# HGRN2 chunked recurrence and gated short convolution, merged and projected

A Trainium2 kernel in Tile, and a series of changes to it. Each change is traced through the code, then its result is given.

The kernel normalizes and transposes `x`, applies the adaptive shift and scale, and keeps the result as `hi` and `lo` tiles `h_hi` and `h_lo` in the 64-slot pool `big`. For each of eight head and channel tiles, `head` runs the chunked gated recurrence and `conv_tile` the causal convolution, with TensorE projections into PSUM, VectorE and ScalarE arithmetic in the pool `tmp`, and results stored to the DRAM tiles `y_scr`. A loop over 32 column tiles then computes the merge gates into `g_scr`, accumulates the residual gate in `gacc`, and reloads the first sequence half of eight `y_scr` tiles, with the other eight following it. The last phase takes each half of the sequence through the two up projections, the `w_o` product, the output norm and the residual sum. Tile derives every semaphore from the tiles that instructions read and write, and a slot is reused only after all accessors of its earlier tile.

## The reference

~~~python
import jax, jax.numpy as jnp
from jax import lax
import numpy as np
D_MODEL = 2048
BATCH = 1
SEQ = 1024
DEPTH = 1
CHUNK = 64
EPS = 1e-6
D_A = D_MODEL // 2
A_HEADS = 8
A_DK = D_A // A_HEADS
A_DV = D_A // A_HEADS
D_B = D_MODEL // 2
CONV_W = 3
N_BRANCH = 2
IN_SIZES = (D_A, D_A, D_A, D_A, D_B, D_B, D_B, D_B)
IN_COLS = sum(IN_SIZES)
kernel_name = "hgrn2_shortconv_gated_hybrid"
def rms_norm(x, gain):
    xf = x.astype(jnp.float32)
    y = xf * lax.rsqrt(jnp.mean(xf * xf, axis=-1, keepdims=True) + EPS)
    return (y * gain.astype(jnp.float32)).astype(x.dtype)
def hgrn2_chunkwise(q, log_f, k, v):
    bsz, s, h, dk = q.shape
    dv = v.shape[-1]
    n = s // CHUNK
    q, log_f, k = (t.reshape(bsz, n, CHUNK, h, dk) for t in (q, log_f, k))
    v = v.reshape(bsz, n, CHUNK, h, dv)
    b = jnp.cumsum(log_f, axis=2)
    b_mid = b[:, :, CHUNK // 2 - 1:CHUNK // 2]
    b_last = b[:, :, CHUNK - 1:]
    q_rel = q * jnp.exp(b - b_mid)
    k_rel = k * jnp.exp(b_mid - b)
    scores = jnp.einsum('bnthd,bnshd->bnhts', q_rel, k_rel)
    causal = jnp.tril(jnp.ones((CHUNK, CHUNK), dtype=bool))
    scores = jnp.where(causal, scores, 0.0)
    o_intra = jnp.einsum('bnhts,bnshv->bnthv', scores, v)
    d_state = jnp.einsum('bnshd,bnshv->bnhdv', k * jnp.exp(b_last - b), v)
    decay = jnp.exp(b_last[:, :, 0])
    def step(state, inp):
        ds_c, dec_c = inp
        return dec_c[..., None] * state + ds_c, state
    state0 = jnp.zeros((bsz, h, dk, dv), jnp.float32)
    _, state_before = lax.scan(step, state0, (jnp.moveaxis(d_state, 1, 0), jnp.moveaxis(decay, 1, 0)))
    state_before = jnp.moveaxis(state_before, 0, 1)
    o_inter = jnp.einsum('bnthd,bnhdv->bnthv', q * jnp.exp(b), state_before)
    return (o_intra + o_inter).reshape(bsz, s, h, dv)
def causal_depthwise_conv(u, w, bias):
    s = u.shape[1]
    up = jnp.pad(u, ((0, 0), (CONV_W - 1, 0), (0, 0)))
    y = bias
    for j in range(CONV_W):
        y = y + w[j] * up[:, j:j + s]
    return y
def setup_inputs(seed: int = 0) -> dict:
    key = jax.random.key(seed)
    ks = jax.random.split(key, 16)
    f32 = jnp.float32
    nrm = lambda k, shape, scale: (jax.random.normal(k, shape, f32) * scale)
    return {
        "x": nrm(ks[0], (BATCH, SEQ, D_MODEL), 1.0),
        "c": nrm(ks[1], (BATCH, D_MODEL), 1.0),
        "w_ada": nrm(ks[2], (DEPTH, D_MODEL, 3 * D_MODEL), D_MODEL ** -0.5),
        "b_ada": nrm(ks[3], (DEPTH, 3 * D_MODEL), 0.02),
        "g_pre": 1.0 + nrm(ks[4], (DEPTH, D_MODEL), 0.02),
        "w_in": nrm(ks[5], (DEPTH, D_MODEL, IN_COLS), D_MODEL ** -0.5),
        "lb_logits": nrm(ks[6], (DEPTH + 1, D_A), 0.1),
        "g_head_a": 1.0 + nrm(ks[7], (DEPTH, A_DV), 0.02),
        "conv_w": nrm(ks[8], (DEPTH, CONV_W, D_B), CONV_W ** -0.5),
        "conv_b": nrm(ks[9], (DEPTH, D_B), 0.02),
        "w_up_a": nrm(ks[10], (DEPTH, D_A, D_MODEL), D_A ** -0.5),
        "w_up_b": nrm(ks[11], (DEPTH, D_B, D_MODEL), D_B ** -0.5),
        "w_merge": nrm(ks[12], (DEPTH, D_MODEL, N_BRANCH * D_MODEL), D_MODEL ** -0.5),
        "b_merge": nrm(ks[13], (DEPTH, N_BRANCH * D_MODEL), 0.02),
        "w_o": nrm(ks[14], (DEPTH, D_MODEL, D_MODEL), D_MODEL ** -0.5),
        "g_post": 1.0 + nrm(ks[15], (DEPTH, D_MODEL), 0.02),
    }
def reference(x, c, w_ada, b_ada, g_pre, w_in, lb_logits, g_head_a, conv_w, conv_b,
              w_up_a, w_up_b, w_merge, b_merge, w_o, g_post):
    bsz, s, _ = x.shape
    split_at = [int(v) for v in np.cumsum(IN_SIZES)[:-1]]
    lb_all = jnp.cumsum(jax.nn.softmax(lb_logits.astype(jnp.float32), axis=0), axis=0)
    c_act = jax.nn.silu(c)
    for l in range(DEPTH):
        mod = jnp.einsum('bd,de->be', c_act, w_ada[l]) + b_ada[l]
        shift, scale, gate = (m[:, None, :] for m in jnp.split(mod, 3, axis=-1))
        h = rms_norm(x, g_pre[l]) * (1.0 + scale) + shift
        proj = jnp.einsum('bsd,de->bse', h, w_in[l])
        q_a, f_a, i_a, z_a, gate_bb, gate_cc, v_b, z_b = jnp.split(proj, split_at, axis=-1)
        lb = lb_all[l]
        f = lb + (1.0 - lb) * jax.nn.sigmoid(f_a.astype(jnp.float32))
        log_f = jnp.log(f)
        k_a = 1.0 - f
        heads = lambda t: t.reshape(bsz, s, A_HEADS, -1)
        o_a = hgrn2_chunkwise(heads(q_a.astype(jnp.float32)), heads(log_f), heads(k_a),
                              heads(i_a.astype(jnp.float32)))
        o_a = rms_norm(o_a, g_head_a[l]).reshape(bsz, s, D_A).astype(x.dtype)
        y_a = o_a * jax.nn.silu(z_a)
        conv_out = causal_depthwise_conv(gate_cc * v_b, conv_w[l], conv_b[l])
        y_b = gate_bb * conv_out * jax.nn.silu(z_b)
        p_a = jnp.einsum('bse,ed->bsd', y_a, w_up_a[l])
        p_b = jnp.einsum('bse,ed->bsd', y_b, w_up_b[l])
        merge = jax.nn.sigmoid(jnp.einsum('bsd,de->bse', h, w_merge[l]) + b_merge[l])
        m_a, m_b = jnp.split(merge, N_BRANCH, axis=-1)
        out = jnp.einsum('bsd,de->bse', m_a * p_a + m_b * p_b, w_o[l])
        x = x + gate * rms_norm(out, g_post[l])
    return x
_drawn_inputs = setup_inputs
def setup_inputs(seed=0):
    import zlib
    import numpy as np
    out = dict(_drawn_inputs(seed))
    spreads = {}
    factors = {'g_pre': 3.018,
     'lb_logits': 3.998,
     'g_head_a': 64.0,
     'conv_b': 37.842,
     'b_merge': 8.0,
     'g_post': 14.766}
    for name, (base, spread) in spreads.items():
        noise = np.random.default_rng([zlib.crc32(name.encode()), seed]).standard_normal(out[name].shape)
        drawn = base * np.exp(spread * noise) if base else spread * noise
        out[name] = __import__('jax').numpy.asarray(drawn.astype(out[name].dtype))
    for name, factor in factors.items():
        out[name] = (out[name] * factor).astype(out[name].dtype)
    return out
~~~

## The kernel

This version passes the check below.

~~~python
from contextlib import ExitStack
import concourse.bass as bass
import concourse.tile as tile
from concourse import mybir
from concourse.masks import make_identity
from concourse._compat import with_exitstack
F32 = mybir.dt.float32
F32R = mybir.dt.float32
U8 = mybir.dt.uint8
AF = mybir.ActivationFunctionType
ALU = mybir.AluOpType
AX = mybir.AxisListType
P = 128
S = 1024
D = 2048
KT = D // P
HS = 512
NH = 8
CH = 64
EPS = 1e-6
@with_exitstack
def tile_hgrn2_shortconv_block(
    ctx: ExitStack,
    tc: tile.TileContext,
    x, c, w_ada, b_ada, g_pre, w_in, lb_logits, g_head_a, conv_w, conv_b,
    w_up_a, w_up_b, w_merge, b_merge, w_o, g_post, out,
):
    nc = tc.nc
    mult, add, sub = ALU.mult, ALU.add, ALU.subtract
    x = x[0]
    out = out[0]
    w_ada_v = w_ada[0].rearrange("(k p) (t e) -> p k t e", p=P, t=3)
    w_in_v = w_in[0].rearrange("(k p) e -> p k e", p=P)
    w_merge_v = w_merge[0].rearrange("(k p) e -> p k e", p=P)
    w_up_a_v = w_up_a[0].rearrange("(k p) e -> p k e", p=P)
    w_up_b_v = w_up_b[0].rearrange("(k p) e -> p k e", p=P)
    w_o_v = w_o[0].rearrange("(k p) e -> p k e", p=P)
    const = ctx.enter_context(tc.tile_pool(name="const", bufs=1))
    big = ctx.enter_context(tc.tile_pool(name="big", bufs=64))
    wst = ctx.enter_context(tc.tile_pool(name="wst", bufs=4))
    dram = ctx.enter_context(tc.tile_pool(name="dram", bufs=1, space=bass.MemoryType.DRAM))
    psum = ctx.enter_context(tc.tile_pool(name="psum", bufs=4, space=bass.MemoryType.PSUM))
    y_scr = [dram.tile([P, S], F32, name=f"y_scr{i}") for i in range(16)]
    g_scr = [dram.tile([P, S], F32, name=f"g_scr{i}") for i in range(32)]
    def ps(tag, name):
        return psum.tile([P, HS], F32, tag=tag, name=name)
    def bigt(dt, name):
        return big.tile([P, HS], dt, tag="big", name=name)
    ident = const.tile([P, P], F32, name="ident")
    make_identity(nc, ident)
    ones = const.tile([P, P], F32, name="ones")
    nc.vector.memset(ones, 1.0)
    scan_m = const.tile([P, HS], F32, name="scan_m")
    nc.vector.memset(scan_m, 1.0)
    nc.vector.memset(scan_m.rearrange("p (c t) -> p c t", t=CH)[:, :, 0:1], 0.0)
    eps_t = const.tile([P, 1], F32, name="eps_t")
    nc.vector.memset(eps_t, EPS)
    cmask_f = const.tile([P, P], F32, name="cmask_f")
    nc.gpsimd.memset(cmask_f, 1.0)
    nc.gpsimd.affine_select(
        out=cmask_f, in_=cmask_f, pattern=[[1, P]], compare_op=ALU.is_ge,
        fill=0.0, base=0, channel_multiplier=-1,
    )
    nc.gpsimd.memset(cmask_f[0:CH, CH:P], 0.0)
    cmask = const.tile([P, 4, P], U8, name="cmask")
    for j in range(4):
        nc.vector.tensor_copy(out=cmask[:, j, :], in_=cmask_f)
    sc_buf = [const.tile([P, 4, P], F32, name=f"sc_buf{i}") for i in range(2)]
    for t in sc_buf:
        nc.gpsimd.memset(t, 0.0)
    rows_a = const.tile([96, P], F32, name="rows_a")
    rows_b = const.tile([49, P], F32, name="rows_b")
    b_rows = b_ada[0].rearrange("(n p) -> n p", p=P)
    nc.sync.dma_start(out=rows_a[0:16], in_=c[0].rearrange("(n p) -> n p", p=P))
    nc.scalar.dma_start(out=rows_a[16:32], in_=g_pre[0].rearrange("(n p) -> n p", p=P))
    nc.scalar.dma_start(out=rows_a[32:64], in_=b_rows[0:32])
    nc.scalar.dma_start(out=rows_a[64:96], in_=b_merge[0].rearrange("(n p) -> n p", p=P))
    nc.scalar.dma_start(out=rows_b[0:24], in_=conv_w[0].rearrange("j (n p) -> (j n) p", p=P))
    nc.scalar.dma_start(out=rows_b[24:32], in_=conv_b[0].rearrange("(n p) -> n p", p=P))
    nc.scalar.dma_start(out=rows_b[32:48], in_=lb_logits.rearrange("r (n p) -> (r n) p", p=P))
    nc.scalar.dma_start(out=rows_b[48:49], in_=g_head_a)
    cols = const.tile([P, 96 + 49], F32, name="cols")
    pc = ps("aux", "pc")
    nc.tensor.transpose(out=pc[:, 0:96], in_=rows_a, identity=ident[0:96, 0:96])
    nc.tensor.transpose(out=pc[:, 96:145], in_=rows_b, identity=ident[0:49, 0:49])
    nc.vector.tensor_copy(out=cols, in_=pc[:, 0:145])
    gpre_c = cols[:, 16:32]
    bshift_c = cols[:, 32:48]
    bscale_c = cols[:, 48:64]
    bm_c = cols[:, 64:96]
    cw_c = cols[:, 96:120]
    cb_c = cols[:, 120:128]
    gh_c = cols[:, 144:145]
    c_act = const.tile([P, 16], F32, name="c_act")
    nc.scalar.activation(out=c_act, in_=cols[:, 0:16], func=AF.Sigmoid)
    nc.vector.tensor_mul(out=c_act, in0=c_act, in1=cols[:, 0:16])
    lbt = const.tile([P, 6, 8], F32, name="lbt")
    l0, l1 = cols[:, 128:136], cols[:, 136:144]
    nc.vector.tensor_max(lbt[:, 0, :], l0, l1)
    nc.vector.tensor_sub(lbt[:, 1, :], l0, lbt[:, 0, :])
    nc.vector.tensor_sub(lbt[:, 2, :], l1, lbt[:, 0, :])
    nc.scalar.activation(out=lbt[:, 1:3, :], in_=lbt[:, 1:3, :], func=AF.Exp)
    nc.vector.tensor_add(lbt[:, 3, :], lbt[:, 1, :], lbt[:, 2, :])
    nc.vector.reciprocal(out=lbt[:, 3, :], in_=lbt[:, 3, :])
    nc.vector.tensor_mul(lbt[:, 4, :], lbt[:, 1, :], lbt[:, 3, :])
    nc.vector.tensor_scalar(out=lbt[:, 5, :], in0=lbt[:, 4, :], scalar1=-1.0, scalar2=1.0, op0=mult, op1=add)
    noml = const.tile([P, 8], F32, name="noml")
    nc.vector.tensor_scalar(out=noml, in0=lbt[:, 5, :], scalar1=-1.0, scalar2=None, op0=mult)
    lb_c, oml_c = lbt[:, 4, :], lbt[:, 5, :]
    def load_w(view, k0, e0, eng=None):
        raw = wst.tile([P, 4, P], F32, tag="raw", name="w_raw")
        (eng or nc.sync).dma_start(out=raw, in_=view[:, k0:k0 + 4, e0:e0 + P])
        hi = wst.tile([P, 4, P], F32R, tag="whi", name="w_hi")
        nc.scalar.copy(out=hi, in_=raw)
        lo = wst.tile([P, 4, P], F32R, tag="wlo", name="w_lo")
        nc.vector.tensor_sub(out=lo, in0=raw, in1=hi.bitcast(F32))
        return hi, lo
    def load_w_rows(view, k, e0):
        raw = wst.tile([P, HS], F32, tag="raw", name="w_raw")
        nc.sync.dma_start(out=raw, in_=view[:, k, e0:e0 + HS])
        hi = wst.tile([P, HS], F32R, tag="whi", name="w_hi")
        nc.scalar.copy(out=hi, in_=raw)
        lo = wst.tile([P, HS], F32R, tag="wlo", name="w_lo")
        nc.vector.tensor_sub(out=lo, in0=raw, in1=hi.bitcast(F32))
        return hi, lo
    def mm3(o, ah, al, bh, bl, first, last):
        nc.tensor.matmul(o, ah, bh, start=first, stop=last)
    h_hi = [[None, None] for _ in range(KT)]
    h_lo = [[None, None] for _ in range(KT)]
    xT = [[None, None] for _ in range(KT)]
    with tc.tile_pool(name="start", bufs=2) as sp:
        ss = const.tile([P, 8, 4], F32, name="ss")
        rr = const.tile([P, 8], F32, name="rr")
        for hf in range(2):
            xt = []
            for st in range(4):
                si = hf * 4 + st
                row = []
                for q in range(4):
                    t = bigt(F32, f"x_{si}_{q}")
                    nc.sync.dma_start(out=t, in_=x[si * P:(si + 1) * P, q * HS:(q + 1) * HS])
                    junk = sp.tile([P, HS], F32, tag="junk", name="junk")
                    nc.scalar.activation(out=junk, in_=t, func=AF.Square, accum_out=ss[:, si, q:q + 1])
                    row.append(t)
                nc.vector.tensor_reduce(out=rr[:, si:si + 1], in_=ss[:, si, :], axis=AX.X, op=add)
                nc.scalar.activation(out=rr[:, si:si + 1], in_=rr[:, si:si + 1], func=AF.Sqrt, scale=1.0 / D, bias=eps_t)
                nc.vector.reciprocal(out=rr[:, si:si + 1], in_=rr[:, si:si + 1])
                for q in range(4):
                    nc.vector.tensor_scalar(out=row[q], in0=row[q], scalar1=rr[:, si:si + 1], scalar2=None, op0=mult)
                xt.append(row)
            for k in range(KT):
                p = ps("aux", "px")
                for st in range(4):
                    nc.tensor.transpose(out=p[:, st * P:(st + 1) * P], in_=xt[st][k // 4][:, (k % 4) * P:(k % 4 + 1) * P], identity=ident)
                t = bigt(F32, f"xT_{k}_{hf}")
                if k % 2:
                    nc.vector.tensor_copy(out=t, in_=p)
                else:
                    nc.scalar.copy(out=t, in_=p)
                xT[k][hf] = t
        a_c = const.tile([P, 16], F32, name="a_c")
        sh_c = const.tile([P, 16], F32, name="sh_c")
        G = 2
        gps = [[ps("mm", f"g{g}_{hf}") for hf in range(2)] for g in range(G)]
        gcol = [0, 1024]
        gw = None
        for j in range(8):
            acc = sp.tile([P, 2, 256], F32, tag="acc", name="acc")
            for kq in range(4):
                raw = sp.tile([P, 4, 2, 256], F32, tag="araw", name="araw", bufs=2)
                for kk in range(4):
                    nc.sync.dma_start(out=raw[:, kk], in_=w_ada_v[:, kq * 4 + kk, 0:2, j * 256:(j + 1) * 256])
                for kk in range(4):
                    k = kq * 4 + kk
                    if k == 0:
                        nc.vector.tensor_scalar(out=acc, in0=raw[:, kk], scalar1=c_act[:, k:k + 1], scalar2=None, op0=mult)
                    else:
                        nc.vector.scalar_tensor_tensor(out=acc, in0=raw[:, kk], scalar=c_act[:, k:k + 1], in1=acc, op0=mult, op1=add)
            if j % 2 == 0:
                gw = [load_w(w_in_v, j * 2, gcol[g]) for g in range(G)]
            pa = ps("aux", "pa")
            for t in range(2):
                for b in range(2):
                    nc.tensor.matmul(pa[:, t * 2 + b:t * 2 + b + 1], acc[:, t, b * P:(b + 1) * P], ones[:, 0:1],
                                     start=(t == 0 and b == 0), stop=(t == 1 and b == 1), skip_group_check=True)
            k2 = slice(2 * j, 2 * j + 2)
            nc.vector.tensor_add(out=sh_c[:, k2], in0=pa[:, 0:2], in1=bshift_c[:, k2])
            nc.vector.tensor_add(out=a_c[:, k2], in0=pa[:, 2:4], in1=bscale_c[:, k2])
            nc.vector.scalar_tensor_tensor(out=a_c[:, k2], in0=a_c[:, k2], scalar=1.0, in1=gpre_c[:, k2], op0=add, op1=mult)
            for k in (2 * j, 2 * j + 1):
                for hf in range(2):
                    h32 = sp.tile([P, HS], F32, tag="h32", name="h32")
                    nc.scalar.activation(out=h32, in_=xT[k][hf], func=AF.Identity, scale=a_c[:, k:k + 1], bias=sh_c[:, k:k + 1])
                    hi = bigt(F32R, f"hh_{k}_{hf}")
                    nc.scalar.copy(out=hi, in_=h32)
                    lo = bigt(F32R, f"hl_{k}_{hf}")
                    nc.vector.tensor_sub(out=lo, in0=h32, in1=hi.bitcast(F32))
                    h_hi[k][hf], h_lo[k][hf] = hi, lo
                for g in range(G):
                    for hf in range(2):
                        mm3(gps[g][hf], gw[g][0][:, k % 4], gw[g][1][:, k % 4], h_hi[k][hf], h_lo[k][hf], k == 0, k == KT - 1)
    def etile(view, e0):
        pt = [ps("mm", "pt0"), ps("mm", "pt1")]
        for kq in range(4):
            wh, wl = load_w(view, kq * 4, e0)
            for kk in range(4):
                k = kq * 4 + kk
                for hf in range(2):
                    mm3(pt[hf], wh[:, kk], wl[:, kk], h_hi[k][hf], h_lo[k][hf], k == 0, k == KT - 1)
        return pt
    tmp = tc.tile_pool(name="tmp", bufs=2)
    tp = tmp.__enter__()
    def tt(tag, name, bufs=None):
        return tp.tile([P, HS], F32, tag=tag, name=name, bufs=bufs or 2)
    def silu_from(pz, nm):
        sg = tt("m", nm + "_sg", 4)
        nc.scalar.activation(out=sg, in_=pz, func=AF.Sigmoid)
        zs = tt("m", nm, 4)
        nc.vector.tensor_mul(out=zs, in0=pz, in1=sg)
        return zs
    s_prev = [None]
    def head(hd):
        e = hd * P
        if hd == 0:
            pq, pf = gps
        else:
            pf = etile(w_in_v, 1024 + e)
        st = []
        for hf in range(2):
            sig = tt("k", "sig")
            nc.scalar.activation(out=sig, in_=pf[hf], func=AF.Sigmoid)
            st.append(sig)
        hs = []
        for hf in range(2):
            sig = st[hf]
            lf = tt("lf", "lf", 1)
            nc.scalar.activation(out=lf, in_=sig, func=AF.Ln, scale=oml_c[:, hd:hd + 1], bias=lb_c[:, hd:hd + 1])
            kk = sig
            nc.vector.tensor_scalar(out=kk, in0=sig, scalar1=noml[:, hd:hd + 1], scalar2=oml_c[:, hd:hd + 1], op0=mult, op1=add)
            b = tt("b", "b")
            nc.vector.tensor_tensor_scan(out=b, data0=scan_m, data1=lf, initial=0.0, op0=mult, op1=add)
            b3 = b.rearrange("p (c t) -> p c t", t=CH)
            e2 = tt("e2", "e2")
            e3 = tt("e3", "e3")
            nc.vector.tensor_sub(out=e2.rearrange("p (c t) -> p c t", t=CH), in0=b3,
                                 in1=b3[:, :, CH // 2 - 1:CH // 2].to_broadcast([P, HS // CH, CH]))
            nc.vector.tensor_sub(out=e3.rearrange("p (c t) -> p c t", t=CH),
                                 in0=b3[:, :, CH - 1:CH].to_broadcast([P, HS // CH, CH]), in1=b3)
            e1 = tt("e1", "e1")
            nc.scalar.activation(out=e1, in_=e2, func=AF.Exp)
            nc.scalar.activation(out=e2, in_=e2, func=AF.Exp, scale=-1.0)
            nc.scalar.activation(out=e3, in_=e3, func=AF.Exp)
            nc.scalar.activation(out=b, in_=b, func=AF.Exp)
            dec = tp.tile([P, HS // CH, 1], F32, tag="dec", name="dec")
            nc.vector.tensor_copy(out=dec, in_=b3[:, :, CH - 1:CH])
            nc.vector.tensor_mul(out=e2, in0=e2, in1=kk)
            nc.vector.tensor_mul(out=e3, in0=e3, in1=kk)
            pk = ps("aux", "pk")
            for j in range(4):
                nc.tensor.transpose(out=pk[:, j * P:(j + 1) * P], in_=e3[:, j * P:(j + 1) * P], identity=ident)
            ken = tt("ken", "ken")
            nc.scalar.copy(out=ken, in_=pk)
            hs.append((e1, e2, b, ken, dec))
        if hd != 0:
            pq = etile(w_in_v, e)
        for hf in range(2):
            e1, e2, eb, ken, dec = hs[hf]
            nc.vector.tensor_mul(out=e1, in0=e1, in1=pq[hf])
            nc.vector.tensor_mul(out=eb, in0=eb, in1=pq[hf])
        pi = etile(w_in_v, 2048 + e)
        vn = []
        for hf in range(2):
            vT = tt("m", "vT", 4)
            nc.scalar.copy(out=vT, in_=pi[hf])
            pv = ps("aux", "pv")
            for j in range(4):
                nc.tensor.transpose(out=pv[:, j * P:(j + 1) * P], in_=vT[:, j * P:(j + 1) * P], identity=ident)
            v = tt("vn", "vn")
            nc.vector.tensor_copy(out=v, in_=pv)
            vn.append(v)
        os = []
        for hf in range(2):
            e1, e2, eb, ken, dec = hs[hf]
            v = vn[hf]
            psc = ps("aux", "psc")
            for j in range(4):
                js = slice(j * P, (j + 1) * P)
                nc.tensor.matmul(psc[:, js], e2[:, js], e1[:, js], start=(j == 0), stop=(j == 3), skip_group_check=True)
            sc = sc_buf[hf]
            nc.vector.copy_predicated(out=sc.rearrange("p a b -> p (a b)"), mask=cmask.rearrange("p a b -> p (a b)"), data=psc)
            stt = tp.tile([P, 9, P], F32, tag="st", name="st")
            pd = [ps("aux", "pd0"), ps("aux", "pd1")]
            for ch in range(8):
                blk, o = ch // 2, (ch % 2) * CH
                nc.tensor.matmul(pd[ch % 2][:, blk * P:(blk + 1) * P], ken[o:o + CH, blk * P:(blk + 1) * P],
                                 v[o:o + CH, blk * P:(blk + 1) * P], start=(blk == 0), stop=(blk == 3), skip_group_check=True)
            for ch in range(8):
                blk = ch // 2
                dsc = pd[ch % 2][:, blk * P:(blk + 1) * P]
                if hf == 0 and ch == 0:
                    nc.vector.tensor_copy(out=stt[:, 1, :], in_=dsc)
                    continue
                prev = stt[:, ch, :] if ch > 0 else s_prev[0][:, 8, :]
                nc.vector.scalar_tensor_tensor(out=stt[:, ch + 1, :], in0=prev, scalar=dec[:, ch, :], in1=dsc, op0=mult, op1=add)
            po = ps("aux", "po")
            for j in range(4):
                nc.tensor.matmul(po[:, j * P:(j + 1) * P], v[:, j * P:(j + 1) * P], sc[:, j, :],
                                 start=(j == 0), stop=False, skip_group_check=True)
            for ch in range(8):
                if hf == 0 and ch == 0:
                    continue
                prev = stt[:, ch, :] if ch > 0 else s_prev[0][:, 8, :]
                nc.tensor.matmul(po[:, ch * CH:(ch + 1) * CH], prev, eb[:, ch * CH:(ch + 1) * CH],
                                 start=False, stop=(ch == 7), skip_group_check=True)
            s_prev[0] = stt
            sq = tt("m", "sq", 4)
            nc.scalar.activation(out=sq, in_=po, func=AF.Square)
            pss = ps("aux", "pss")
            nc.tensor.matmul(pss, ones, sq, start=True, stop=True)
            r = tt("m", "r", 4)
            nc.scalar.activation(out=r, in_=pss, func=AF.Ln, scale=1.0 / P, bias=eps_t)
            nc.scalar.activation(out=r, in_=r, func=AF.Exp, scale=-0.5)
            on = tt("on", "on")
            nc.vector.scalar_tensor_tensor(out=on, in0=po, scalar=gh_c, in1=r, op0=mult, op1=mult)
            os.append(on)
        pz = etile(w_in_v, 3072 + e)
        for hf in range(2):
            zs = silu_from(pz[hf], "zs")
            on = os[hf]
            nc.vector.tensor_mul(out=on, in0=on, in1=zs)
            nc.gpsimd.dma_start(out=y_scr[hd][:, hf * HS:(hf + 1) * HS], in_=on)
    def conv_tile(ct):
        e = ct * P
        pcc = etile(w_in_v, 5120 + e)
        cc = []
        for hf in range(2):
            t = tt("m", "cc", 4)
            nc.scalar.copy(out=t, in_=pcc[hf])
            cc.append(t)
        pv = etile(w_in_v, 6144 + e)
        u = tp.tile([P, S + 2], F32, tag="u", name="u", bufs=1)
        nc.gpsimd.memset(u[:, 0:2], 0.0)
        for hf in range(2):
            nc.vector.tensor_mul(out=u[:, 2 + hf * HS:2 + (hf + 1) * HS], in0=cc[hf], in1=pv[hf])
        yb = []
        for hf in range(2):
            t = tt("on", "cv")
            o = hf * HS
            nc.vector.tensor_scalar(out=t, in0=u[:, o:o + HS], scalar1=cw_c[:, ct:ct + 1], scalar2=cb_c[:, ct:ct + 1], op0=mult, op1=add)
            for j in (1, 2):
                nc.vector.scalar_tensor_tensor(out=t, in0=u[:, o + j:o + j + HS], scalar=cw_c[:, j * 8 + ct:j * 8 + ct + 1], in1=t, op0=mult, op1=add)
            yb.append(t)
        pb = etile(w_in_v, 4096 + e)
        for hf in range(2):
            nc.vector.tensor_mul(out=yb[hf], in0=yb[hf], in1=pb[hf])
        pz = etile(w_in_v, 7168 + e)
        for hf in range(2):
            zs = silu_from(pz[hf], "zsb")
            nc.vector.tensor_mul(out=yb[hf], in0=yb[hf], in1=zs)
            nc.gpsimd.dma_start(out=y_scr[8 + ct][:, hf * HS:(hf + 1) * HS], in_=yb[hf])
    for i in range(NH):
        head(i)
        conv_tile(i)
    tmp.__exit__(None, None, None)
    late = ctx.enter_context(tc.tile_pool(name="late", bufs=1))
    gg = late.tile([P, 4, HS], F32, name="gg")
    ypool = tc.tile_pool(name="ypool", bufs=16)
    yp = ypool.__enter__()
    y_hi = [[None] * 16 for _ in range(2)]
    y_lo = [[None] * 16 for _ in range(2)]
    def load_y(hf, i, alloc):
        raw = yp.tile([P, HS], F32, tag="yraw", name="y_raw", bufs=2)
        nc.sync.dma_start(out=raw, in_=y_scr[i][:, hf * HS:(hf + 1) * HS])
        hi, lo = alloc(f"yh{i}"), alloc(f"yl{i}")
        nc.scalar.copy(out=hi, in_=raw)
        nc.vector.tensor_sub(out=lo, in0=raw, in1=hi.bitcast(F32))
        y_hi[hf][i], y_lo[hf][i] = hi, lo
    with tc.tile_pool(name="mg", bufs=2) as mp:
        gacc = None
        for et in range(32):
            pt = etile(w_merge_v, et * P)
            for hf in range(2):
                gt = mp.tile([P, HS], F32, tag="gt", name="gt", bufs=2)
                nc.scalar.activation(out=gt, in_=pt[hf], func=AF.Sigmoid, bias=bm_c[:, et:et + 1])
                nc.gpsimd.dma_start(out=g_scr[et][:, hf * HS:(hf + 1) * HS], in_=gt)
            eb = et // 8
            if et % 8 == 0:
                gacc = mp.tile([P, HS], F32, tag="gacc", name="gacc", bufs=1)
            for k in (2 * (et % 8), 2 * (et % 8) + 1):
                raw = wst.tile([P, HS], F32, tag="raw", name="w_raw")
                nc.sync.dma_start(out=raw, in_=w_ada_v[:, k, 2, eb * HS:(eb + 1) * HS])
                if k == 0:
                    nc.vector.tensor_scalar(out=gacc, in0=raw, scalar1=c_act[:, 0:1], scalar2=None, op0=mult)
                else:
                    nc.vector.scalar_tensor_tensor(out=gacc, in0=raw, scalar=c_act[:, k:k + 1], in1=gacc, op0=mult, op1=add)
            if et % 8 == 7:
                pg = ps("aux", "pg")
                nc.tensor.matmul(pg, ones, gacc, start=True, stop=True)
                bg = mp.tile([P, 2, HS], F32, tag="bg", name="bg", bufs=1)
                nc.gpsimd.dma_start(out=bg[:, 0, :], in_=b_ada[:, 2 * D + eb * HS:2 * D + (eb + 1) * HS].to_broadcast([P, HS]))
                nc.gpsimd.dma_start(out=bg[:, 1, :], in_=g_post[:, eb * HS:(eb + 1) * HS].to_broadcast([P, HS]))
                nc.vector.tensor_add(out=gg[:, eb, :], in0=pg, in1=bg[:, 0, :])
                nc.vector.tensor_mul(out=gg[:, eb, :], in0=gg[:, eb, :], in1=bg[:, 1, :])
            if et >= 16 and et % 2 == 0:
                load_y(0, (et - 16) // 2, lambda n: yp.tile([P, HS], F32R, tag="yp", name=n))
        for i in range(8, 16):
            load_y(0, i, lambda n: bigt(F32R, n))
    m_hi = [[None] * 16 for _ in range(2)]
    m_lo = [[None] * 16 for _ in range(2)]
    with tc.tile_pool(name="ph2", bufs=2) as p2:
        sso = late.tile([P, 8, 4], F32, name="sso")
        ro = late.tile([P, 8], F32, name="ro")
        for hf in range(2):
            hsl = slice(hf * HS, (hf + 1) * HS)
            for d in range(16):
                pab = []
                gts = []
                for br, view in ((0, w_up_a_v), (1, w_up_b_v)):
                    g = p2.tile([P, HS], F32, tag="g", name="g", bufs=3)
                    nc.gpsimd.dma_start(out=g, in_=g_scr[br * 16 + d][:, hsl])
                    pt = ps("mm", "pu")
                    for kq in range(2):
                        wh, wl = load_w(view, kq * 4, d * P)
                        for kk in range(4):
                            k = kq * 4 + kk
                            mm3(pt, wh[:, kk], wl[:, kk], y_hi[hf][br * 8 + k], y_lo[hf][br * 8 + k], k == 0, k == 7)
                    nc.vector.tensor_mul(out=g, in0=g, in1=pt)
                    gts.append(g)
                nc.vector.tensor_add(out=gts[0], in0=gts[0], in1=gts[1])
                hi, lo = bigt(F32R, f"mh{d}"), bigt(F32R, f"ml{d}")
                nc.scalar.copy(out=hi, in_=gts[0])
                nc.vector.tensor_sub(out=lo, in0=gts[0], in1=hi.bitcast(F32))
                m_hi[hf][d], m_lo[hf][d] = hi, lo
            if hf == 0:
                for i in range(16):
                    load_y(1, i, (lambda n: yp.tile([P, HS], F32R, tag="yp", name=n)) if i < 8 else (lambda n: bigt(F32R, n)))
            og = [bigt(F32, f"og{j}") for j in range(16)]
            for eb in range(4):
                po = [ps("mm", f"po{s}") for s in range(4)]
                for k in range(16):
                    wh, wl = load_w_rows(w_o_v, k, eb * HS)
                    for s in range(4):
                        sl = slice(s * P, (s + 1) * P)
                        mh, ml = m_hi[hf][k][:, sl], m_lo[hf][k][:, sl]
                        nc.tensor.matmul(po[s], mh, wh, start=(k == 0), stop=(k==15))
                for s in range(4):
                    junk = p2.tile([P, HS], F32, tag="junk", name="junk", bufs=1)
                    nc.scalar.activation(out=junk, in_=po[s], func=AF.Square, accum_out=sso[:, hf * 4 + s, eb:eb + 1])
                    nc.vector.tensor_mul(out=og[s * 4 + eb], in0=po[s], in1=gg[:, eb, :])
            for s in range(4):
                si = hf * 4 + s
                rs = ro[:, si:si + 1]
                nc.vector.tensor_reduce(out=rs, in_=sso[:, si, :], axis=AX.X, op=add)
                nc.scalar.activation(out=rs, in_=rs, func=AF.Sqrt, scale=1.0 / D, bias=eps_t)
                nc.vector.reciprocal(out=rs, in_=rs)
                for eb in range(4):
                    xr = p2.tile([P, HS], F32, tag="xr", name="xr", bufs=3)
                    nc.gpsimd.dma_start(out=xr, in_=x[si * P:(si + 1) * P, eb * HS:(eb + 1) * HS])
                    o = og[s * 4 + eb]
                    nc.vector.scalar_tensor_tensor(out=xr, in0=o, scalar=rs, in1=xr, op0=mult, op1=add)
                    nc.sync.dma_start(out=out[si * P:(si + 1) * P, eb * HS:(eb + 1) * HS], in_=xr)
    ypool.__exit__(None, None, None)
_INS = ['x', 'c', 'w_ada', 'b_ada', 'g_pre', 'w_in', 'lb_logits', 'g_head_a', 'conv_w', 'conv_b',
        'w_up_a', 'w_up_b', 'w_merge', 'b_merge', 'w_o', 'g_post']
_OUTS = [((1, 1024, 2048), 'float32')]
def kernel(**inputs):
    import numpy as _np
    import concourse.bacc as _bacc
    import concourse.tile as _tile
    from concourse import mybir as _mybir
    from concourse.bass_utils import run_bass_kernel_spmd as _run
    nc = _bacc.Bacc("TRN2", target_bir_lowering=False, num_devices=1, dynamic_dma_scratch_size=2048)
    arrays, args = {}, []
    for name in _INS:
        a = _np.ascontiguousarray(inputs[name])
        arrays[f"in_{name}_dram"] = a
        args.append(nc.dram_tensor(f"in_{name}_dram", a.shape, _mybir.dt.from_np(a.dtype), kind="ExternalInput").ap())
    for i, (shape, dtype) in enumerate(_OUTS):
        dt = _mybir.dt.from_np(_np.dtype(dtype))
        args.append(nc.dram_tensor(f"out_{i}_dram", shape, dt, kind="ExternalOutput").ap())
    with _tile.TileContext(nc) as tc:
        tile_hgrn2_shortconv_block(tc, *args)
    r = _run(nc, [arrays], core_ids=[0])
    got = tuple(r.results[0][f"out_{i}_dram"] for i in range(len(_OUTS)))
    return got[0]
~~~

## The check

Each version is built for the chip and then run in the instruction-level simulator with its race detector on. The run must end, and the outputs must be finite and agree with the reference within bounds. A version can fail by a data race (a PSUM bank conflict among them), a semaphore race, a deadlock, NaN or inf, wrong values, a read of memory that it has not written, or a refusal by the build. The simulator fills memory that was never written with NaN and refuses most reads of bytes that still belong to an earlier tile. Tile gives a tile its slot at its first write; tiles of one tag take their slots in the order in which the code first writes them, while other ready work may be reordered; a deadlock over slots is found when the kernel is built.

## Change 1, to the kernel above

~~~diff
--- before.py
+++ after.py
@@ -5,7 +5,7 @@
 from concourse.masks import make_identity
 from concourse._compat import with_exitstack
 F32 = mybir.dt.float32
-F32R = mybir.dt.float32
+F32R = mybir.dt.float32r
 U8 = mybir.dt.uint8
 AF = mybir.ActivationFunctionType
 ALU = mybir.AluOpType
@@ -124,7 +124,9 @@
         nc.vector.tensor_sub(out=lo, in0=raw, in1=hi.bitcast(F32))
         return hi, lo
     def mm3(o, ah, al, bh, bl, first, last):
-        nc.tensor.matmul(o, ah, bh, start=first, stop=last)
+        nc.tensor.matmul(o, ah, bh, start=first, stop=False)
+        nc.tensor.matmul(o, ah, bl, start=False, stop=False)
+        nc.tensor.matmul(o, al, bh, start=False, stop=last)
     h_hi = [[None, None] for _ in range(KT)]
     h_lo = [[None, None] for _ in range(KT)]
     xT = [[None, None] for _ in range(KT)]
@@ -442,7 +444,9 @@
                     for s in range(4):
                         sl = slice(s * P, (s + 1) * P)
                         mh, ml = m_hi[hf][k][:, sl], m_lo[hf][k][:, sl]
-                        nc.tensor.matmul(po[s], mh, wh, start=(k == 0), stop=(k==15))
+                        nc.tensor.matmul(po[s], mh, wh, start=(k == 0), stop=False)
+                        nc.tensor.matmul(po[s], mh, wl, start=False, stop=False)
+                        nc.tensor.matmul(po[s], ml, wh, start=False, stop=(k == 15))
                 for s in range(4):
                     junk = p2.tile([P, HS], F32, tag="junk", name="junk", bufs=1)
                     nc.scalar.activation(out=junk, in_=po[s], func=AF.Square, accum_out=sso[:, hf * 4 + s, eb:eb + 1])
~~~

The change makes `F32R` the `float32r` dtype and has `mm3` and the `w_o` loop accumulate three products, hi·hi, hi·lo and lo·hi, instead of one. Two things are to be checked: whether each `hi` and `lo` tile is written in a form that a `float32r` matmul may read, and whether only the first matmul into each PSUM tile, at `k == 0`, starts its accumulation.

`nc.scalar.copy(out=hi, in_=raw)` and `nc.vector.tensor_sub(out=lo, in0=raw, in1=hi.bitcast(F32))` write the weight tiles; the same pair of instructions fills the `h_hi`, `y_hi` and `m_hi` tiles and their `lo` partners. All are allocated as `F32R`, so a compute engine writes each with `float32r` as its output dtype, while the DMAs land in `raw`, an `F32` tile. Both operands of every product in `mm3` and in the `w_o` loop are then `F32R`. The subtraction reads the stored `hi`, so `lo` is its remainder, up to the rounding of its own `float32r` write, and of the four products only lo·lo is left out.

Each `pt[hf]` and `po[s]` is `[P, HS]` in `F32`: 2 KiB, one bank of its own. Over sixteen steps it takes 48 matmuls, and only the first product at `k == 0` carries a true `start`; the other 47 have `start=False`. The Trainium skill, "TensorE: Matmul & The Clock Gate", has matmuls complete in program order, so the one clear precedes every addition. Matmuls interleaved for another `hf` or `s` go to another bank.

Verdict: it passes the check.

Result: the version passed the check.

## Change 2, on top of change 1

~~~diff
--- before.py
+++ after.py
@@ -473,7 +473,7 @@
     import concourse.tile as _tile
     from concourse import mybir as _mybir
     from concourse.bass_utils import run_bass_kernel_spmd as _run
-    nc = _bacc.Bacc("TRN2", target_bir_lowering=False, num_devices=1, dynamic_dma_scratch_size=2048)
+    nc = _bacc.Bacc("TRN2", target_bir_lowering=False, num_devices=1, dynamic_dma_scratch_size=4096)
     arrays, args = {}, []
     for name in _INS:
         a = _np.ascontiguousarray(inputs[name])
~~~

The change raises `dynamic_dma_scratch_size` from 2048 to 4096 in the `Bacc` constructor and leaves the kernel body alone. Two things are to be checked: whether the pools open together in each phase, `ypool` and `ph2` beside `const`, `big`, `wst` and `late` included, fit in the SBUF left per partition, and whether the `nc.gpsimd.dma_start` descriptors fit in the scratch.

During the last phase `const`, `big`, `wst`, `late`, `ypool` and `ph2` are open together. Per partition the `const` tiles come to 10.19 KiB, `big` to 64 × 2 = 128, and `wst` to three tags × 4 × 2 = 24. `late` holds `gg`, `sso` and `ro`, 8.16 KiB; `ypool` holds 16 slots of `yp` and 2 of `yraw`, 36 KiB. That is 206.34 KiB.

The Trainium skill, "SBUF — State Buffer", gives 224 KiB per partition, from which the descriptor scratch is taken. With 4096 bytes reserved, 220 KiB stay, and no more than 13.66 are left for `ph2`. Its tags ask for three `g`, one `junk` and three `xr` slots of 2 KiB: 14 KiB. The earlier `start`, `tmp` and `mg` get past: they need 28, 55.09 and 10 KiB, and about 57.81, 57.81 and 13.66 are left for them, so allocation stops at `ph2`.

The scratch itself is ample: a 128-row `nc.gpsimd.dma_start` makes nine 16-byte descriptors per engine and side, 144 bytes. The kernel cannot be built because `ph2` has no room.

Verdict: the build refuses it.

Result: the version was refused by the build.

~~~text
ValueError: Not enough space for pool "ph2" with 14 kb per partition, max_allocated=0 in MemoryType.SB. There was 13.5 kb per partition left
  Pool allocated at kernel.py:412
  line 486, in kernel: tile_hgrn2_shortconv_block(tc, *args)
~~~

## Change 3, on top of change 1

~~~diff
--- before.py
+++ after.py
@@ -217,7 +217,7 @@
     def silu_from(pz, nm):
         sg = tt("m", nm + "_sg", 4)
         nc.scalar.activation(out=sg, in_=pz, func=AF.Sigmoid)
-        zs = tt("m", nm, 4)
+        zs = tt("zs", nm)
         nc.vector.tensor_mul(out=zs, in0=pz, in1=sg)
         return zs
     s_prev = [None]
@@ -291,19 +291,21 @@
             sc = sc_buf[hf]
             nc.vector.copy_predicated(out=sc.rearrange("p a b -> p (a b)"), mask=cmask.rearrange("p a b -> p (a b)"), data=psc)
             stt = tp.tile([P, 9, P], F32, tag="st", name="st")
-            pd = [ps("aux", "pd0"), ps("aux", "pd1")]
-            for ch in range(8):
-                blk, o = ch // 2, (ch % 2) * CH
-                nc.tensor.matmul(pd[ch % 2][:, blk * P:(blk + 1) * P], ken[o:o + CH, blk * P:(blk + 1) * P],
-                                 v[o:o + CH, blk * P:(blk + 1) * P], start=(blk == 0), stop=(blk == 3), skip_group_check=True)
-            for ch in range(8):
-                blk = ch // 2
-                dsc = pd[ch % 2][:, blk * P:(blk + 1) * P]
-                if hf == 0 and ch == 0:
-                    nc.vector.tensor_copy(out=stt[:, 1, :], in_=dsc)
-                    continue
-                prev = stt[:, ch, :] if ch > 0 else s_prev[0][:, 8, :]
-                nc.vector.scalar_tensor_tensor(out=stt[:, ch + 1, :], in0=prev, scalar=dec[:, ch, :], in1=dsc, op0=mult, op1=add)
+            for g in range(2):
+                pd = ps("aux", "pd")
+                for j in range(4):
+                    ch = g * 4 + j
+                    blk, o = ch // 2, (ch % 2) * CH
+                    nc.tensor.matmul(pd[:, j * P:(j + 1) * P], ken[o:o + CH, blk * P:(blk + 1) * P],
+                                     v[o:o + CH, blk * P:(blk + 1) * P], start=(j == 0), stop=(j == 3), skip_group_check=True)
+                for j in range(4):
+                    ch = g * 4 + j
+                    if hf == 0 and ch == 0:
+                        nc.vector.tensor_copy(out=stt[:, 1, :], in_=pd[:, 0:P])
+                        continue
+                    prev = stt[:, ch, :] if ch > 0 else s_prev[0][:, 8, :]
+                    nc.vector.scalar_tensor_tensor(out=stt[:, ch + 1, :], in0=prev, scalar=dec[:, ch, :], in1=pd[:, j * P:(j + 1) * P],
+                                                   op0=mult, op1=add)
             po = ps("aux", "po")
             for j in range(4):
                 nc.tensor.matmul(po[:, j * P:(j + 1) * P], v[:, j * P:(j + 1) * P], sc[:, j, :],
@@ -371,7 +373,7 @@
     y_hi = [[None] * 16 for _ in range(2)]
     y_lo = [[None] * 16 for _ in range(2)]
     def load_y(hf, i, alloc):
-        raw = yp.tile([P, HS], F32, tag="yraw", name="y_raw", bufs=2)
+        raw = wst.tile([P, HS], F32, tag="yraw", name="y_raw", bufs=2)
         nc.sync.dma_start(out=raw, in_=y_scr[i][:, hf * HS:(hf + 1) * HS])
         hi, lo = alloc(f"yh{i}"), alloc(f"yl{i}")
         nc.scalar.copy(out=hi, in_=raw)
@@ -473,7 +475,7 @@
     import concourse.tile as _tile
     from concourse import mybir as _mybir
     from concourse.bass_utils import run_bass_kernel_spmd as _run
-    nc = _bacc.Bacc("TRN2", target_bir_lowering=False, num_devices=1, dynamic_dma_scratch_size=2048)
+    nc = _bacc.Bacc("TRN2", target_bir_lowering=False, num_devices=1)
     arrays, args = {}, []
     for name in _INS:
         a = _np.ascontiguousarray(inputs[name])
~~~

The change gives `zs` its own tag, computes chunk states through one `pd` tile per four chunks, moves `y_raw` into `wst`, and drops the explicit `dynamic_dma_scratch_size`. Two things are to be checked: whether matmuls from both `ken` partition halves may write one `pd` bank as ordered, and whether all pools open together fit in the SBUF left beside the default scratch.

In the new loop `ken[o:o + CH, blk * P:(blk + 1) * P]` takes `o` as 0, 64, 0, 64 for `j` 0 to 3, and all four matmuls write columns of one `pd`, a single 2 KiB bank. The column ranges are disjoint and only `j == 0` starts the bank. The contraction rows still alternate between two row tiles, and the Trainium skill, "PSUM — Partial Sum Buffer", forbids different row tiles from writing one bank at the same time. If two of them overlapped, that would break the bank rule, but it concerns running matmuls, and the pools are sized before any runs.

Without the explicit argument the scratch is the default 16 KiB, leaving 208 of 224 KiB. `const` takes 10.19, `big` 128, and `wst` 24 plus two `yraw` slots, 28; at most 41.81 KiB stay for `tmp`. There `m` has four 2 KiB slots, 8; `k`, `b`, `e1`, `e2`, `e3`, `ken`, `vn`, `on` and `zs` two each, 36; `lf` 2, `st` 9, `u` 4.03 and `dec` 0.06. The sum, 59.09 KiB, does not fit, so the build stops at `tmp`.

Verdict: the build refuses it.

Result: the version was refused by the build.

~~~text
ValueError: Not enough space for pool "tmp" with 59.09375 kb per partition, max_allocated=0 in MemoryType.SB. There was 41.65625 kb per partition left
  Pool allocated at kernel.py:214
  line 488, in kernel: tile_hgrn2_shortconv_block(tc, *args)
~~~

## Change 4, to the kernel above

~~~diff
--- before.py
+++ after.py
@@ -369,7 +369,7 @@
     y_hi = [[None] * 16 for _ in range(2)]
     y_lo = [[None] * 16 for _ in range(2)]
     def load_y(hf, i, alloc):
-        raw = yp.tile([P, HS], F32, tag="yraw", name="y_raw", bufs=2)
+        raw = wst.tile([P, HS], F32, tag="yraw", name="y_raw", bufs=2)
         nc.sync.dma_start(out=raw, in_=y_scr[i][:, hf * HS:(hf + 1) * HS])
         hi, lo = alloc(f"yh{i}"), alloc(f"yl{i}")
         nc.scalar.copy(out=hi, in_=raw)
~~~

The change allocates the `y_raw` tile of `load_y` from `wst` instead of `yp`, keeping its tag `yraw` and two buffers. Two things are to be checked: whether `wst` with the added `yraw` slots fits in SBUF beside `const`, `big` and `tmp`, and whether each `yraw` slot is refilled only after the copy to `hi` and the subtraction into `lo` have read it.

`wst` is opened with `bufs=4` and holds `raw`, `whi` and `wlo` in 2 KiB slots, 24 KiB; two `yraw` slots make it 28. Beside it stand `const` with 10.19 KiB, `big` with 128 and the 2 KiB scratch, so about 55.81 of 224 KiB stay for `tmp`. Its tags sum to 55.09: `m` 8, eight two-slot tags 32, `lf` 2, `st` 9, `u` 4.03, `dec` 0.06. In the last phase `ypool` shrinks from 36 to 32 KiB by the same 4, and about 15.66 KiB remain for the 14 of `ph2` or the 10 of `mg`. The pool `start` needs 28 where `tmp` later stands, so every phase fits.

Each call of `load_y` writes `raw` by one `nc.sync.dma_start`. It is read by `nc.scalar.copy(out=hi, in_=raw)` and by the subtraction into `lo`, on two engines. With two slots the third call takes the first call's slot. The release of a tile depends on all its accessors, so the third DMA is made to wait for the first copy and the first subtraction, and no unread byte is overwritten.

Verdict: it passes the check.

Result: the version passed the check.

## Change 5, on top of change 1

~~~diff
--- before.py
+++ after.py
@@ -217,7 +217,7 @@
     def silu_from(pz, nm):
         sg = tt("m", nm + "_sg", 4)
         nc.scalar.activation(out=sg, in_=pz, func=AF.Sigmoid)
-        zs = tt("m", nm, 4)
+        zs = tt("zs", nm)
         nc.vector.tensor_mul(out=zs, in0=pz, in1=sg)
         return zs
     s_prev = [None]
~~~

The change moves the `zs` tile of `silu_from` from the four-slot tag `m` to its own two-slot tag `zs` in the `tmp` pool. Two things are to be checked: whether each `zs` slot is rewritten only after the multiply into `on` or `yb[hf]` has read it, and whether `tmp` with the added slots fits in SBUF beside `const`, `big` and `wst`.

`silu_from` writes `zs` with `nc.vector.tensor_mul(out=zs, in0=pz, in1=sg)`. Its one reader follows in the caller: `nc.vector.tensor_mul(out=on, in0=on, in1=zs)` in `head`, or the multiply into `yb[hf]` in `conv_tile`. Each caller makes two `zs` tiles, one per `hf`, and each is read before the next is written in the code. With two slots the third tile takes the first one's slot, whose release depends on that multiply. VectorE both writes and reads the tile, and that multiply comes before the third tile's write in the code, so the wait is on earlier work. The tag `m` keeps four slots for `sg`, `vT`, `cc`, `sq` and `r`, of which at most a pair is needed together.

The new tag adds two slots of 2 KiB, which takes `tmp` from 55.09 to 59.09 KiB. A partition has 224; the scratch takes 2, `const` 10.19, `big` 128 and `wst` 24, leaving about 59.81. `tmp` is closed by `tmp.__exit__(None, None, None)` before `late` and `ypool` open, so later phases carry none of the addition.

Verdict: it passes the check.

Result: the version passed the check.

## Change 6, on top of change 4

~~~diff
--- before.py
+++ after.py
@@ -215,7 +215,7 @@
     def silu_from(pz, nm):
         sg = tt("m", nm + "_sg", 4)
         nc.scalar.activation(out=sg, in_=pz, func=AF.Sigmoid)
-        zs = tt("m", nm, 4)
+        zs = tt("zs", nm)
         nc.vector.tensor_mul(out=zs, in0=pz, in1=sg)
         return zs
     s_prev = [None]
@@ -442,7 +442,9 @@
                     for s in range(4):
                         sl = slice(s * P, (s + 1) * P)
                         mh, ml = m_hi[hf][k][:, sl], m_lo[hf][k][:, sl]
-                        nc.tensor.matmul(po[s], mh, wh, start=(k == 0), stop=(k==15))
+                        nc.tensor.matmul(po[s], mh, wh, start=(k == 0), stop=False)
+                        nc.tensor.matmul(po[s], mh, wl, start=False, stop=False)
+                        nc.tensor.matmul(po[s], ml, wh, start=False, stop=(k == 15))
                 for s in range(4):
                     junk = p2.tile([P, HS], F32, tag="junk", name="junk", bufs=1)
                     nc.scalar.activation(out=junk, in_=po[s], func=AF.Square, accum_out=sso[:, hf * 4 + s, eb:eb + 1])
@@ -469,7 +471,7 @@
     import concourse.tile as _tile
     from concourse import mybir as _mybir
     from concourse.bass_utils import run_bass_kernel_spmd as _run
-    nc = _bacc.Bacc("TRN2", target_bir_lowering=False, num_devices=1, dynamic_dma_scratch_size=2048)
+    nc = _bacc.Bacc("TRN2", target_bir_lowering=False, num_devices=1)
     arrays, args = {}, []
     for name in _INS:
         a = _np.ascontiguousarray(inputs[name])
~~~

The change gives `zs` its own two-slot tag, accumulates three products per step in the `w_o` loop, and drops the explicit `dynamic_dma_scratch_size`. Two things are to be checked: whether the pools open together in each phase fit in the SBUF left beside the default scratch, and whether the products with `wl` and `ml` add to `po[s]` only the remainders missing from `mh` and `wh`.

Four pools share SBUF while the heads run: `const`, `big`, `wst` and `tmp`. With `dynamic_dma_scratch_size` gone from the constructor, the scratch is the default 16 KiB, so 208 of a partition's 224 KiB are usable. `const` takes 10.19 KiB, `big` 64 × 2 = 128, and `wst` 28: three tags of four 2 KiB slots, plus the two `yraw` slots that the version it starts from already keeps there. At most 41.81 KiB remain.

`tmp` asks for `m`, four slots, 8 KiB; `k`, `b`, `e1`, `e2`, `e3`, `ken`, `vn`, `on` and now `zs`, two slots each, 36; `lf` 2; `st` two of 4.5, 9; `u` 4.03; `dec` 0.06. That is 59.09 KiB, over 17 KiB more than is left, so `tmp` cannot be placed and the kernel is not built.

The products are harmless. `F32R` is `float32` here, so `hi` is a full copy, each `lo` is the source minus itself, and the terms with `wl` and `ml` would add zeros to `po[s]`.

Verdict: the build refuses it.

Result: the version was refused by the build.

~~~text
ValueError: Not enough space for pool "tmp" with 59.09375 kb per partition, max_allocated=0 in MemoryType.SB. There was 41.65625 kb per partition left
  Pool allocated at kernel.py:212
  line 484, in kernel: tile_hgrn2_shortconv_block(tc, *args)
~~~
